# A change to a kernel

A Trainium2 kernel in Tile. Each change is traced through the code before it is run; then its result is given, and at the end why.

## The inputs

From the reference program:

~~~python
D_MODEL = 1024
BATCH = 1
SEQ = 1024
DEPTH = 2
N_MIXERS = 2
N_A_LAYERS = (DEPTH + 1) // 2
N_B_LAYERS = DEPTH // 2
RMS_EPS = 1e-6
LRU_WIDTH = D_MODEL
LRU_HEADS = 4
LRU_BLOCK = LRU_WIDTH // LRU_HEADS
CONV_WIDTH = 4
LRU_C = 8.0
RWKV_HEAD = 64
RWKV_HEADS = D_MODEL // RWKV_HEAD
DECAY_LORA = 64
AAA_LORA = 64
GATE_LORA = 128
RWKV_GN_EPS = 64e-5
MEM_LEN = 256
MEM_HEADS = 4
MEM_HEAD_DIM = D_MODEL // MEM_HEADS
D_FF = 4 * D_MODEL
kernel_name = "hybrid_rglru_rwkv7_memxattn"
~~~

The reference program's inputs, by name, type and shape:

~~~text
x: float32 [1, 1024, 1024]
mem: float32 [1, 256, 1024]
ln_gains: float32 [2, 6, 1024]
mem_norm: float32 [1024]
a_conv_w: float32 [1, 4, 1024]
a_conv_b: float32 [1, 1024]
a_w_in: float32 [1, 1024, 2048]
a_b_in: float32 [1, 2048]
a_gate_w: float32 [1, 2, 4, 256, 256]
a_gate_b: float32 [1, 2, 4, 256]
a_lambda: float32 [1, 1024]
a_w_out: float32 [1, 1024, 1024]
a_b_out: float32 [1, 1024]
b_mu: float32 [1, 6, 1024]
b_w_rkv: float32 [1, 3, 1024, 1024]
b_w0: float32 [1, 1024]
b_w1: float32 [1, 1024, 64]
b_w2: float32 [1, 64, 1024]
b_a0: float32 [1, 1024]
b_a1: float32 [1, 1024, 64]
b_a2: float32 [1, 64, 1024]
b_g1: float32 [1, 1024, 128]
b_g2: float32 [1, 128, 1024]
b_k_k: float32 [1, 1024]
b_k_a: float32 [1, 1024]
b_r_k: float32 [1, 16, 64]
b_gn_g: float32 [1, 1024]
b_gn_b: float32 [1, 1024]
b_w_o: float32 [1, 1024, 1024]
c_w_q: float32 [2, 1024, 1024]
c_w_kv: float32 [2, 1024, 2048]
c_w_o: float32 [2, 1024, 1024]
m_w_up: float32 [2, 1024, 4096]
m_w_down: float32 [2, 4096, 1024]
~~~

## The kernel

This version passes the check below. Parts that the changes do not touch are left out, as marked.

~~~python
from contextlib import ExitStack
import concourse.bass as bass
import concourse.tile as tile
from concourse import mybir
from concourse.masks import make_identity
F32 = mybir.dt.float32
F32R = mybir.dt.float32r
AF = mybir.ActivationFunctionType
ALU = mybir.AluOpType
AX = mybir.AxisListType
PSUM = bass.MemoryType.PSUM
DRAM = bass.MemoryType.DRAM
BUFS = {"u": 38, "wr": 4}
D = 1024
KT = 8
EPS = 1e-6
class Nothing:
    def __getattr__(self, name):
        return self
    def __getitem__(self, key):
        return self
    def __call__(self, *a, **k):
        return self
    def __iter__(self):
        return iter([self, self])
class Net:
    def __init__(self, ctx, tc, I, plan=None):
        self.rec = plan is None
        self.plan = [] if self.rec else plan
        self.taken = self.loaded = self.split_done = 0
        self.raws, self.parts = {}, {}
# ... lines 32 to 34 left out
        if self.rec:
            self.tc = self.nc = self.ctx = Nothing()
            ctx = tc = Nothing()
        else:
            self.tc, self.nc, self.ctx = tc, tc.nc, ctx
        self.cpool = ctx.enter_context(tc.tile_pool(name="cp", bufs=1))
        self.up = ctx.enter_context(tc.tile_pool(name="up", bufs=1))
        self.zp = ctx.enter_context(tc.tile_pool(name="zp", bufs=1))
        self.sp = ctx.enter_context(tc.tile_pool(name="sp", bufs=24))
        self.pstack = None
        self.psum_layout(4, 0)
        self.dp = ctx.enter_context(tc.tile_pool(name="dp", bufs=1, space=DRAM))
# ... lines 47 to 53 left out
    def nm(self, s):
        self.n += 1
        return f"{s}{self.n}"
    def const(self, shape, name):
        return self.cpool.tile(shape, F32, name=name, tag=name)
    def unit(self, dt=F32, tag="u"):
        return self.up.tile([128, 1024], dt, name=self.nm(tag), tag=tag, bufs=BUFS[tag])
    def big(self, dt=F32):
        return self.zp.tile([128, 8, 1024], dt, name=self.nm("z"), tag="z")
    def halves(self, t):
        return t.rearrange("p (h k) t -> p h (k t)", h=2).rearrange("p h (k t) -> p h k t", t=512)
    def small(self, n=4):
        return self.sp.tile([128, 4], F32, name=self.nm("s"), tag="s")[:, :n]
    def psum_layout(self, two, one):
        if self.rec:
            self.pp = self.pq = Nothing()
            return
        if self.pstack is not None:
            self.pstack.close()
        self.pstack = self.ctx.enter_context(ExitStack())
        pool = lambda n, b: self.pstack.enter_context(self.tc.tile_pool(name=self.nm(n), bufs=b, space=PSUM))
        self.pp = pool("pp", two)
        self.pq = pool("pq", one) if one else None
    def psum(self):
        return self.pp.tile([128, 1024], F32, name=self.nm("p"), tag="p")
    def bank(self):
        return self.pq.tile([128, 512], F32, name=self.nm("q"), tag="q")
    def dram(self, shape):
        n = self.nm("d")
        return self.dp.tile(shape, F32, name=n, tag=n)
# ... lines 84 to 86 left out
        def add(name, ap, n):
            rows.append((name, ap.rearrange("a (k p) -> (a k) p", p=128), n * 8))
# ... lines 89 to 109 left out
        def flush():
            nonlocal batch, start
            t = self.unit()
            o = 0
            for ap, n in batch:
                nc.sync.dma_start(t[o:o + n, 0:128], ap)
                o += n
            p = self.psum()
            nc.tensor.transpose(p[:, :o], t[:o, 0:128], self.ident[:o, :o])
            nc.vector.tensor_copy(self.colt[:, start:start + o], p[:, :o])
            start += o
            batch = []
# ... lines 122 to 128 left out
    def col(self, name, k):
        i = self.coli[name] + k
        return self.colt[:, i:i + 1]
    def colv(self, name, n=8):
        i = self.coli[name]
        return self.colt[:, i:i + n]
    def bcast(self, row):
        t = self.unit()
        self.nc.sync.dma_start(t, row.partition_broadcast(128))
        return t
    def split(self, src, h=None, l=None, view=None):
        h = self.unit(F32R) if h is None else h
        l = self.unit(F32R) if l is None else l
        hv, lv = (h, l) if view is None else (view(h), view(l))
        self.nc.scalar.copy(hv, src)
        self.nc.vector.tensor_sub(lv, src, hv)
        return h, l
# ... lines 146 to 162 left out
    def take(self, desc):
# ... lines 164 to 174 left out
        self.advance(i)
        return self.parts.pop(i)
    def advance(self, i):
        while self.split_done < min(self.loaded, i + 1 + self.depth):
            j = self.split_done
            self.parts[j] = self.split(self.raws.pop(j))
            self.split_done += 1
    def wf(self, w, f):
        return self.take(("f", w[:, f * 128:f * 128 + 128]))
    def wk(self, rows):
        return self.take(("k", rows if isinstance(rows, list) else [rows]))
    def mm3(self, o, a, b, first, last):
        ah, al = a
        bh, bl = b
        mm = self.nc.tensor.matmul
        mm(o, ah, bh, start=first, stop=False)
        mm(o, ah, bl, start=False, stop=False)
        mm(o, al, bh, start=False, stop=last)
    def rstd(self, src, junk, n=D, eps=EPS):
        nc = self.nc
        ss = self.small(1)
        nc.scalar.activation(junk, src, AF.Square, accum_out=ss)
        v = self.small(1)
        nc.gpsimd.tensor_scalar(v, ss, 1.0 / n, eps, ALU.mult, ALU.add)
        r = self.small(1)
        nc.gpsimd.tensor_tensor(r, v, self.nhalf[:, :1], ALU.pow)
        return r
    def prenorm_tile(self, x):
        o = self.unit()
        r = self.rstd(x, o)
        self.nc.vector.tensor_scalar(o, x, r, None, ALU.mult)
        return o
    def half(self, n=512):
        m = 1024 // n
        h = [self.unit(F32R) for _ in range(KT // m)]
        l = [self.unit(F32R) for _ in range(KT // m)]
        at = lambda t, k: t[k // m][:, (k % m) * n:(k % m) * n + n]
        return [(at(h, k), at(l, k)) for k in range(KT)]
    def transpose_in(self, xs, g, raw=None):
        nc = self.nc
        n = 128 * len(xs)
        dst = self.half(n)
        for k in range(KT):
# ... lines 218 to 223 left out
            h, l = dst[k]
            nc.scalar.activation(h, o, AF.Copy, scale=gc)
            nc.vector.scalar_tensor_tensor(l, o, gc, h, ALU.mult, ALU.subtract)
            if raw is not None:
                nc.scalar.activation(raw[:, k, :], o, AF.Copy, scale=gc)
        return dst
    def fphase(self, w, fs, x, evac):
        for i in range(0, len(fs), 2):
            pair = fs[i:i + 2]
            ws = [self.wf(w, f) for f in pair]
            ps = [self.psum() for _ in pair]
            for hf in range(2):
                for (wh, wl), p in zip(ws, ps):
                    for k in range(KT):
                        ks = slice(k * 128, k * 128 + 128)
                        s = slice(hf * 512, hf * 512 + 512)
                        self.mm3(p[:, s], (wh[:, ks], wl[:, ks]), x[hf][k],
                                 k == 0, k == KT - 1)
            for f, p in zip(pair, ps):
                evac(f, p)
    def tphase(self, rows, z, post):
        zs = {}
        def zsplit(tt):
            if tt < 8:
                zs[tt] = self.split(z[:, :, tt * 128:tt * 128 + 128], view=lambda t: t.rearrange("p (k t) -> p k t", t=128))
        zsplit(0)
        ws = [self.wk(r) for r in rows]
        zsplit(1)
        for tt in range(8):
            zsplit(tt + 2)
            zh, zl = zs.pop(tt)
            p = self.psum()
            for k in range(KT):
# ... lines 257 to 262 left out
    def tail(self, grow, xsrc, xdst, nextg, raw=None, last=False):
        nc = self.nc
        gb = self.bcast(grow)
        st = {"xs": []}
        xt = []
        rawt = None if raw is None else self.halves(raw)
        def post(tt, src):
            o = self.unit()
# ... lines 271 to 276 left out
            if last:
                return
            st["xs"].append(self.prenorm_tile(x))
            if tt % 4 == 3:
                xt.append(self.transpose_in(st["xs"], nextg, None if raw is None else rawt[:, tt // 4]))
                st["xs"] = []
        return post, xt if raw is None else (rawt, xt)
    def head(self, x, g, raw=None):
        xt = []
        rawt = None if raw is None else self.halves(raw)
        for hf in range(2):
            xs = []
            for i in range(4):
                t = self.unit()
                self.nc.sync.dma_start(t, x[(hf * 4 + i) * 128:(hf * 4 + i) * 128 + 128, :])
                xs.append(self.prenorm_tile(t))
            xt.append(self.transpose_in(xs, g, None if raw is None else rawt[:, hf]))
        return xt if raw is None else (rawt, xt)
    def lncol(self, layer, i):
        return self.coli["ln"] + (layer * 6 + i) * 8
    def rglru_cols(self):
# ... lines 298 to 301 left out
        nc.scalar.activation(a, lam, AF.Abs)
        nc.scalar.activation(a, a, AF.Exp, scale=-1.0)
        nc.scalar.activation(b, a, AF.Ln, bias=1.0)
        nc.vector.tensor_scalar(c, lam, -1.0, 0.0, ALU.mult, ALU.max)
# ... lines 306 to 309 left out
    def rglru(self, xt, post):
# ... lines 311 to 316 left out
        def u_head(hd):
            def evac(f, p):
                k = f - 8
                u = self.unit()
                nc.scalar.activation(u, p, AF.Identity, bias=self.col("b_in", f))
                c = self.unit()
                cw = lambda tap: self.col("conv_w", tap * 8 + k)
                nc.vector.tensor_scalar(c, u, cw(3), self.col("conv_b", k), ALU.mult, ALU.add)
                for s in (1, 2, 3):
                    nc.vector.scalar_tensor_tensor(c[:, s:], u[:, :1024 - s], cw(3 - s), c[:, s:], ALU.mult, ALU.add)
                conv[k] = (c, *self.split(c))
            self.fphase(w_in, [8 + 2 * hd, 9 + 2 * hd], xt, evac)
        def g_head(hd):
            wh, wl = self.take(("g", I["a_gate_w"][0, :, hd]))
            for j in range(2):
                k = 2 * hd + j
                t = []
                for g in range(2):
                    p = self.psum()
                    for hf in range(2):
                        s = slice(hf * 512, hf * 512 + 512)
                        for i in range(2):
                            o = (g * 2 + i) * 256 + j * 128
                            _, ch, cl = conv[2 * hd + i]
                            self.mm3(p[:, s], (wh[:, o:o + 128], wl[:, o:o + 128]), (ch[:, s], cl[:, s]), i == 0, i == 1)
                    y = self.unit()
                    nc.scalar.activation(y, p, AF.Tanh, bias=self.gbh[:, g * 8 + k:g * 8 + k + 1], scale=0.5)
                    t.append(y)
                t1, t2 = t
                sc = self.sp2[:, k:k + 1]
                nc.scalar.activation(t1, t1, AF.Tanh, bias=sc, scale=sc)
                q = self.unit()
                nc.vector.tensor_scalar(q, t1, 1.0, None, ALU.add)
# ... lines 350 to 359 left out
        def y_tiles(fs):
            def evac(f, p):
                y = self.unit()
                nc.scalar.activation(y, p, AF.Gelu_apprx_tanh, bias=self.col("b_in", f))
                ys[f] = y
            self.fphase(w_in, fs, xt, evac)
        def mix(f):
            nc.vector.tensor_mul(z[:, f, :], ys.pop(f), hs.pop(f))
        for hd in range(4):
            u_head(hd)
# ... lines 370 to 376 left out
        def post_b(tt, p):
            t = self.unit()
            nc.vector.tensor_add(t, p, bb)
            post(tt, t)
        w = I["a_w_out"][0]
        self.tphase([w[k * 128:k * 128 + 128, :] for k in range(KT)], z, post_b)
    def memkv(self, layer):
# ... lines 384 to 392 left out
        for q in range(2):
# ... lines 394 to 399 left out
            kt.append(self.split(p))
        ps = [self.psum() for _ in range(2)]
        for k in range(KT):
            wh, wl = self.wk(w[k * 128:k * 128 + 128, 1024:2048])
            for mt in range(2):
                ms = slice(mt * 128, mt * 128 + 128)
                for n in range(2):
                    s = slice(n * 512, n * 512 + 512)
                    self.mm3(ps[mt][:, s], (mt_[k][0][:, ms], mt_[k][1][:, ms]), (wh[:, s], wl[:, s]), k == 0, k == KT - 1)
        vt = [self.split(p) for p in ps]
        return kt, vt
    def xattn(self, layer, xt, post):
        nc, I = self.nc, self.I
        q = {}
        def evac(f, p):
            q[f] = self.split(p)
# ... lines 416 to 418 left out
        def scores(hd, hf):
# ... lines 420 to 434 left out
            for i in range(4):
                s = slice(i * 256, i * 256 + 256)
                nc.scalar.activation(e[:, s], p[:, s], AF.Exp, bias=mx[:, i:i + 1], scale=1.0 / 16.0, accum_out=sm[:, i:i + 1])
            nc.vector.reciprocal(sm, sm)
            for i in range(4):
# ... lines 440 to 442 left out
        def flip(e):
            p = self.psum()
            for mt in range(2):
                for i in range(4):
                    nc.tensor.transpose(p[:, mt * 512 + i * 128:mt * 512 + i * 128 + 128],
                                        e[:, i * 256 + mt * 128:i * 256 + mt * 128 + 128], self.ident)
            return self.split(p)
        def values(hd, hf, pt):
            ph, pl = pt
            p = self.psum()
            for j in range(2):
                c = slice(hd * 256 + j * 128, hd * 256 + j * 128 + 128)
                for mt in range(2):
                    s = slice(mt * 512, mt * 512 + 512)
                    vh, vl = vt[mt]
                    self.mm3(p[:, j * 512:j * 512 + 512], (vh[:, c], vl[:, c]), (ph[:, s], pl[:, s]), mt == 0, mt == 1)
            nc.scalar.copy(z[:, 2 * hd:2 * hd + 2, hf * 512:hf * 512 + 512], p.rearrange("p (j t) -> p j t", t=512))
        steps = [(hd, hf) for hd in range(4) for hf in range(2)]
        es, pts = {}, {}
        for i in range(len(steps) + 2):
            if i < len(steps):
                es[i] = scores(*steps[i])
            if 1 <= i <= len(steps):
                pts[i - 1] = flip(es.pop(i - 1))
            if i >= 2:
                values(*steps[i - 2], pts.pop(i - 2))
        w = I["c_w_o"][layer]
        self.tphase([w[k * 128:k * 128 + 128, :] for k in range(KT)], z, post)
    def mlp(self, layer, xt, acc, post, late=None):
        nc, I = self.nc, self.I
        up, down = I["m_w_up"][layer], I["m_w_down"][layer]
        NC = 16
        def do_up(c):
            out = []
            def evac(f, p):
                r = self.unit()
                nc.scalar.activation(r, p, AF.Relu)
                nc.scalar.activation(r, r, AF.Square)
                out.append(self.split(r))
            self.fphase(up, [2 * c, 2 * c + 1], xt, evac)
            return out
        def do_down(c, r2):
            ws = [self.wk(down[(2 * c + j) * 128:(2 * c + j) * 128 + 128, :]) for j in range(2)]
            for tt in range(8):
# ... lines 487 to 494 left out
                if c == 0:
                    nc.scalar.copy(acc[:, tt, :], p)
                else:
                    nc.vector.tensor_add(acc[:, tt, :], acc[:, tt, :], p)
                if c == NC - 1:
                    post(tt, acc[:, tt, :])
        prev = do_up(0)
        for c in range(NC):
            nxt = do_up(c + 1) if c + 1 < NC else None
            if late is not None and c == NC - 2:
                late()
            do_down(c, prev)
            prev = nxt
LC = 0.5 * 0.6065306597126334
# ... lines 509 to 531 left out
    for h in range(2):
        r = slice(h * 64, h * 64 + 64)
        nc.gpsimd.affine_select(self.mask1[r, 0:64], self.mask1[r, 0:64], pattern=[[1, 64]], base=0,
                                channel_multiplier=-1, compare_op=ALU.is_ge, fill=0.0)
        nc.gpsimd.affine_select(self.mask2[r, :], self.mask2[r, :], pattern=[[1, 64]], base=-1,
                                channel_multiplier=-1, compare_op=ALU.is_ge, fill=0.0)
    self.db = c([128, 256], "db")
    self.pc = c([128, 128], "pc")
    self.ones = c([128, 128], "ones")
    nc.gpsimd.memset(self.ones, 0.0)
    for h in range(2):
        nc.gpsimd.memset(self.ones[h * 64:h * 64 + 64, h * 64:h * 64 + 64], 1.0)
def rwkv_make_mix(self, X, i):
    nc = self.nc
    h = [self.unit(F32R) for _ in range(KT)]
    l = [self.unit(F32R) for _ in range(KT)]
    for k in range(KT):
        m = self.unit()
        mv = m.rearrange("p (h t) -> p h t", h=2)
        nc.scalar.activation(mv, X[:, :, k, :], AF.Copy, scale=self.omu[:, i * 8 + k:i * 8 + k + 1])
        mu = self.col("mu", i * 8 + k)
        nc.vector.scalar_tensor_tensor(mv[:, :, 1:], X[:, :, k, :511], mu, mv[:, :, 1:], ALU.mult, ALU.add)
        nc.vector.scalar_tensor_tensor(m[:, 512:513], X[:, 0, k, 511:512], mu, m[:, 512:513], ALU.mult, ALU.add)
        self.split(m, h[k], l[k])
    return [[(h[k][:, s], l[k][:, s]) for k in range(KT)] for s in (slice(0, 512), slice(512, 1024))]
def rwkv_lora_weights(self, parts):
    nc = self.nc
    raw = self.unit()
    rv = raw.rearrange("p (k c) -> p k c", c=128)
    now, prev = self.unit(), self.unit()
    o = 0
    for w, mu, n in parts:
        cs = slice(o, o + n)
        nc.sync.dma_start(rv[:, :, cs], w.rearrange("(k p) c -> p k c", p=128))
        i = self.coli["mu"] + mu * 8
        for dst, m in ((now, self.omu[:, mu * 8:mu * 8 + 8]), (prev, self.colt[:, i:i + 8])):
            nc.vector.tensor_tensor(dst.rearrange("p (k c) -> p k c", c=128)[:, :, cs], rv[:, :, cs],
                                    m.unsqueeze(2).broadcast_to([128, 8, n]), ALU.mult)
        o += n
    return [self.split(t) for t in (prev, now)]
def rwkv_early(self):
    rwkv_consts(self)
    I = self.I
    return rwkv_lora_weights(self, [(I["b_w1"][0], 1, 64), (I["b_a1"][0], 4, 64)])
def rwkv(self, X, xt, lw_wa, post):
    nc, I = self.nc, self.I
    mm = nc.tensor.matmul
    hgd = self.dram([128, 1024])
    Vd = self.dram([1024, 2, 8, 64])
    MVd = self.dram([16, 128, 8, 128])
    STd = self.dram([16, 128, 8, 128])
    XTd = self.dram([16, 128, 8, 64])
    G1d, G2d = (self.dram([128, 8, 1024]) for _ in range(2))
    rT, Ad, Pd, IPd, PRd = (self.dram([1024, 1024]) for _ in range(5))
    Ld = self.dram([8, 2, 2, 16, 32, 32])
    Xd = self.dram([8, 2, 2, 16, 32, 32])
    Xnd = self.dram([8, 2, 2, 16, 32, 32])
    def lora_in(lw, finish):
        ps = [self.psum() for _ in range(2)]
        for hf in range(2):
            s = slice(hf * 512, hf * 512 + 512)
            for (wh, wl), p in zip(lw, ps):
                for k in range(KT):
                    ks = slice(k * 128, k * 128 + 128)
                    self.mm3(p[:, s], (wh[:, ks], wl[:, ks]), xt[hf][k], k == 0, k == KT - 1)
        sh = self.unit()
        nc.scalar.copy(sh, ps[0])
        hid = self.unit()
        nc.vector.tensor_copy(hid[:, 0:1], ps[1][:, 0:1])
        nc.vector.tensor_add(hid[:, 1:], ps[1][:, 1:], sh[:, :1023])
        finish(hid)
        return hid
    def fin_wa(h):
        nc.scalar.activation(h[0:64, :], h[0:64, :], AF.Tanh)
    def fin_g(h):
        nc.scalar.activation(h, h, AF.Tanh, scale=0.5)
        nc.vector.tensor_scalar(h, h, 0.5, 0.5, ALU.mult, ALU.add)
    hwa = self.split(lora_in(lw_wa, fin_wa))
    lw_g = rwkv_lora_weights(self, [(I["b_g1"][0], 5, 128)])
    hg = lora_in(lw_g, fin_g)
    nc.sync.dma_start(hgd, hg)
    raw = self.unit()
    nc.sync.dma_start(raw[0:64, :], I["b_w2"][0])
    nc.sync.dma_start(raw[64:128, :], I["b_a2"][0])
    wa2 = self.split(raw)
    d01 = self.unit()
    nc.gpsimd.memset(d01, 1.0)
    nc.gpsimd.memset(d01[:, ::64], 0.0)
    xr = rwkv_make_mix(self, X, 0)
    Ps = {}
    def decay(f):
        cs = slice(f * 128, f * 128 + 128)
        c1 = lambda t: t[:, f:f + 1]
        pw, pa = self.psum(), self.psum()
        for p, r in ((pw, slice(0, 64)), (pa, slice(64, 128))):
            for hf in range(2):
                s = slice(hf * 512, hf * 512 + 512)
                self.mm3(p[:, s], (wa2[0][r, cs], wa2[1][r, cs]), (hwa[0][r, s], hwa[1][r, s]), True, True)
        lw = self.unit()
        nc.scalar.activation(lw, pw, AF.Tanh, bias=c1(self.w0h), scale=0.5)
        a = self.unit()
        nc.scalar.activation(a, pa, AF.Tanh, bias=c1(self.a0h), scale=0.5)
        nc.vector.tensor_scalar(lw, lw, -LC, -LC, ALU.mult, ALU.add)
        nc.vector.tensor_scalar(a, a, 0.5, 0.5, ALU.mult, ALU.add)
        nc.sync.dma_start(Ad[cs, :], a)
        cu = self.unit()
        nc.vector.tensor_tensor_scan(cu, d01, lw, 0.0, ALU.mult, ALU.add)
        P = lw
        nc.scalar.activation(P, cu, AF.Exp)
        nc.scalar.activation(cu, cu, AF.Exp, scale=-1.0)
        nc.sync.dma_start(Pd[cs, :], P)
        nc.sync.dma_start(IPd[cs, :], cu)
        nc.gpsimd.tensor_copy(self.pc.rearrange("p (c q) -> p c q", q=8)[:, :, f], P[:, 63::64])
        Ps[f] = P
    def evac_r(f, p):
        t = self.unit()
        nc.scalar.copy(t, p)
        nc.sync.dma_start(rT[f * 128:f * 128 + 128, :], t)
        r = self.unit()
        nc.vector.tensor_mul(r, Ps.pop(f), p)
        nc.sync.dma_start(MVd[:, :, f, 64:128].rearrange("c p t -> p c t"), r.rearrange("p (c t) -> p c t", t=64))
    for f in range(8):
        decay(f)
        self.fphase(I["b_w_rkv"][0, 0], [f], xr, evac_r)
    self.psum_layout(2, 4)
    xk = rwkv_make_mix(self, X, 2)
    mts = {}
    st_k = {}
    ch = lambda t: t.rearrange("p (c t) -> p c t", t=64)
    def prep(f, pk):
        cs = slice(f * 128, f * 128 + 128)
        c1 = lambda t: t[:, f:f + 1]
        P, IP, a, r = (self.unit() for _ in range(4))
        for t, d in ((a, Ad), (r, rT), (P, Pd), (IP, IPd)):
            nc.sync.dma_start(t, d[cs, :])
        kk = self.unit()
        nc.scalar.activation(kk, pk, AF.Copy, scale=self.col("k_k", f))
        kp = self.unit()
        nc.vector.tensor_scalar(kp, a, self.col("k_a", f), c1(self.kam), ALU.mult, ALU.add)
        nc.vector.tensor_mul(kp, kp, pk)
        sq = self.unit()
        nc.scalar.activation(sq, kk, AF.Square)
        nc.vector.scalar_tensor_tensor(r, r, self.col("r_k", f), kp, ALU.mult, ALU.mult)
        at = self.unit()
        nc.vector.scalar_tensor_tensor(ch(at)[:, :, 1:], ch(kk)[:, :, 1:], -1.0, ch(P)[:, :, :63], ALU.mult, ALU.mult)
        nc.vector.tensor_scalar(at[:, ::64], kk[:, ::64], -1.0, None, ALU.mult)
        nc.sync.dma_start(MVd[:, :, f, 0:64].rearrange("c p t -> p c t"), ch(at))
        nc.vector.tensor_mul(a, a, kk)
        nc.vector.tensor_mul(a, a, IP)
        nc.vector.tensor_mul(kp, kp, IP)
        for h in range(2):
            rs = slice(h * 64, h * 64 + 64)
            ob, ok = (0, 64) if h == 0 else (64, 0)
            nc.sync.dma_start(STd[:, rs, f, ob:ob + 64].rearrange("c p t -> p c t"), ch(a)[rs])
            nc.sync.dma_start(STd[:, rs, f, ok:ok + 64].rearrange("c p t -> p c t"), ch(kp)[rs])
        nc.sync.dma_start(PRd[cs, :], r)
        st_k[f] = sq, a, at
    def gram(f):
        sq, a, at = st_k.pop(f)
        ps = self.bank()
        for tt in range(8):
            ts = slice(tt * 128, tt * 128 + 128)
            mm(ps[:, tt * 2:tt * 2 + 2], sq[:, ts], self.ind, start=True, stop=True)
        d2 = self.sp.tile([128, 16], F32, name=self.nm("d2"), tag="d2", bufs=3)
        nc.vector.tensor_scalar(d2.rearrange("p (h t) -> p h t", h=2), ps[:, 0:16].rearrange("p (t h) -> p h t", h=2), 1e-24, None, ALU.max)
        nc.vector.reciprocal(d2, d2)
        for par in range(2):
            for h in range(2):
                nc.sync.dma_start(self.db[h * 64:h * 64 + 64, f * 16 + par * 8:f * 16 + par * 8 + 8],
                                  d2[par * 64:par * 64 + 64, h * 8:h * 8 + 8])
        mt = self.unit()
        dv = self.db[:, f * 16:f * 16 + 16].rearrange("p (a t) -> p t a", a=2)
        for e in range(2):
            pg = self.bank()
            for c in range(8):
                s = slice(c * 64, c * 64 + 64)
                sc = slice(e * 512 + c * 64, e * 512 + c * 64 + 64)
                for h in range(2):
                    rs = slice(h * 64, h * 64 + 64)
                    mm(pg[rs, s], a[rs, sc], at[rs, sc], start=True, stop=True)
            nc.vector.tensor_tensor(mt[:, e * 512:e * 512 + 512].rearrange("p (t a i) -> p t a i", a=2, i=64),
                                    pg.rearrange("p (t a i) -> p t a i", a=2, i=64),
                                    dv[:, e * 4:e * 4 + 4].unsqueeze(3).broadcast_to([128, 4, 2, 64]), ALU.mult)
        for h in range(2):
            for b in range(2):
                rs = slice(h * 64 + b * 32, h * 64 + b * 32 + 32)
                nc.sync.dma_start(Ld[f, h, b].rearrange("c s t -> s c t"), ch(mt)[rs, :, b * 32:b * 32 + 32])
        mts[f] = mt
    def solve(q):
        L = self.unit()
        nc.sync.dma_start(L, Ld[2 * q:2 * q + 2].rearrange("q h b c s t -> (q h b c) (s t)"))
        Lv = L.rearrange("p (s t) -> p s t", t=32)
        xt_ = self.unit()
        nc.gpsimd.memset(xt_, 0.0)
        nc.gpsimd.memset(xt_[:, ::33], 1.0)
        xv_ = xt_.rearrange("p (j t) -> p j t", t=32)
        tmp = self.unit()
        for s in range(31):
            n, m = s + 1, 31 - s
            tv = tmp[:, :n * m].rearrange("p (j t) -> p j t", t=m)
            nc.vector.tensor_tensor(tv, xv_[:, 0:n, s:s + 1].broadcast_to([128, n, m]),
                                    Lv[:, s:s + 1, s + 1:].broadcast_to([128, n, m]), ALU.mult)
            nc.vector.tensor_tensor(xv_[:, 0:n, s + 1:], xv_[:, 0:n, s + 1:], tv, ALU.add)
        nc.vector.tensor_copy(tmp.rearrange("p (s j) -> p s j", j=32), xt_.rearrange("p (j s) -> p s j", s=32))
        nc.sync.dma_start(Xd[2 * q:2 * q + 2].rearrange("q h b c s t -> (q h b c) (s t)"), xt_)
        nc.sync.dma_start(Xnd[2 * q:2 * q + 2].rearrange("q h b c s t -> (q h b c) (s t)"), tmp)
    def merge(q):
        for f in (2 * q, 2 * q + 1):
            XT = self.unit()
            nc.gpsimd.memset(XT, 0.0)
            XN = self.unit()
            xc = ch(XT)
            for h in range(2):
                for b in range(2):
                    rs = slice(h * 64 + b * 32, h * 64 + b * 32 + 32)
                    nc.sync.dma_start(xc[rs, :, b * 32:b * 32 + 32], Xd[f, h, b].rearrange("c s t -> s c t"))
                nc.sync.dma_start(XN[h * 64:h * 64 + 32, 0:512].rearrange("p (c t) -> p c t", t=32),
                                  Xnd[f, h, 0].rearrange("c s t -> s c t"))
            mc = ch(mts.pop(f))
            r0 = [slice(h * 64, h * 64 + 32) for h in range(2)]
            r1 = [slice(h * 64 + 32, h * 64 + 64) for h in range(2)]
            ps = self.bank()
            for c in range(16):
                s = slice(c * 32, c * 32 + 32)
                for h in range(2):
                    mm(ps[r1[h], s], mc[r0[h], c, 32:64], XN[r0[h], s], start=True, stop=True, tile_position=(h * 64, h * 64 + 32))
            for h in range(2):
                nc.scalar.copy(XN[r1[h], 512:1024], ps[r1[h], :])
            ps = self.bank()
            for c in range(16):
                s = slice(c * 32, c * 32 + 32)
                for h in range(2):
                    mm(ps[r0[h], s], XN[r1[h], 512 + c * 32:544 + c * 32], xc[r1[h], c, 32:64],
                       start=True, stop=True, tile_position=(h * 64 + 32, h * 64))
            for h in range(2):
                nc.scalar.copy(xc[r0[h], :, 32:64], ps[r0[h], :].rearrange("p (c t) -> p c t", t=32))
            nc.sync.dma_start(XTd[:, :, f, :].rearrange("c p t -> p c t"), xc)
    def after(f):
        if 0 <= f < 8:
            gram(f)
            if f % 2 == 1:
                solve(f // 2)
        if f >= 3 and f % 2 == 1 and f // 2 - 1 < 4:
            merge(f // 2 - 1)
    for f in range(8):
        self.fphase(I["b_w_rkv"][0, 1], [f], xk, prep)
        after(f - 1)
    xv = rwkv_make_mix(self, X, 3)
    after(7)
    lowr = self.big(F32R)
    raw = self.unit()
    nc.sync.dma_start(raw, hgd)
    hg = self.split(raw, lowr[:, 0, :], lowr[:, 1, :])
    raw = self.unit()
    nc.sync.dma_start(raw, I["b_g2"][0])
    g2 = self.split(raw, lowr[:, 2, :], lowr[:, 3, :])
    def evac_v(f, p):
        cs = slice(f * 128, f * 128 + 128)
        vt = self.unit()
        nc.scalar.copy(vt, p)
        pr = self.unit()
        nc.sync.dma_start(pr, PRd[cs, :])
        vk = self.unit()
        for e in range(2):
            pt = self.bank()
            for i in range(4):
                tt = e * 4 + i
                nc.tensor.transpose(pt[:, i * 128:i * 128 + 128], vt[:, tt * 128:tt * 128 + 128], self.ident)
            nc.scalar.copy(vk[:, e * 512:e * 512 + 512], pt)
        for h in range(2):
            nc.sync.dma_start(Vd[:, h, f, :].rearrange("(t p) i -> p t i", p=128),
                              vk.rearrange("p (t h i) -> p h t i", h=2, i=64)[:, h])
        g1 = self.unit()
        for e in range(2):
            s = slice(e * 512, e * 512 + 512)
            bp = self.bank()
            mm(bp, self.ones, pr[:, s], start=True, stop=True)
            nc.vector.tensor_mul(vt[:, s], vt[:, s], bp)
            gp = self.bank()
            self.mm3(gp, (g2[0][:, cs], g2[1][:, cs]), (hg[0][:, s], hg[1][:, s]), True, True)
            nc.scalar.activation(g1[:, s], gp, AF.Copy, scale=self.col("gn_g", f))
            nc.vector.scalar_tensor_tensor(vt[:, s], vt[:, s], self.col("gn_b", f), gp, ALU.add, ALU.mult)
        for src, dst in ((g1, G1d), (vt, G2d)):
            for h in range(2):
                nc.sync.dma_start(dst[(f % 2) * 64:(f % 2) * 64 + 64, (f // 2) * 2 + h, :], src[h * 64:h * 64 + 64, :])
    for f in range(8):
        self.fphase(I["b_w_rkv"][0, 2], [f], xv, evac_v)
        if f == 0:
            after(9)
    z = self.big()
    svv = lambda t: t.rearrange("p (q h i) -> p q h i", q=8, h=2)
    hr = [slice(0, 64), slice(64, 128)]
    heads = [(q, h) for q in range(4) for h in range(2)]
    cst, gs = {}, [None]
    mvb = [[self.unit()[:, 0:768].rearrange("p (q h w) -> p q h w", q=2, h=2) for _ in range(4)] for _ in range(2)]
    for b in mvb:
        for mv in b:
            for h in range(2):
                nc.gpsimd.memset(mv[hr[1 - h], :, h, :], 0.0)
    def load(c):
        if c >= 16:
            return
        ct = slice(c * 64, c * 64 + 64)
        st, sv, xu = (self.unit() for _ in range(3))
        nc.sync.dma_start(st, STd[c].rearrange("p q t -> p (q t)"))
        pcc = self.pc[:, c * 8:c * 8 + 8].unsqueeze(2)
        mvs = mvb[c % 2]
        for h in range(2):
            nc.sync.dma_start(svv(sv)[hr[1 - h], :, h, :], Vd[ct, h])
        nc.sync.dma_start(xu[:, 0:512].rearrange("p (q t) -> p q t", t=64), XTd[c])
        if c % 2 == 0:
            gs[0] = [self.unit().rearrange("p (k t) -> p k t", t=128) for _ in range(2)]
            for t, d in zip(gs[0], (G1d, G2d)):
                nc.sync.dma_start(t, d[:, :, c * 64:c * 64 + 128])
        cst[c] = dict(st=st, sv=sv, xu=xu, gs=gs[0], mvs=mvs, pcc=pcc, gts=[])
    def load_mv(c):
        if c >= 16:
            return
        mvs, pcc = cst[c]["mvs"], cst[c]["pcc"]
        for g, mv in enumerate(mvs):
            for h in range(2):
                qs = slice(2 * g, 2 * g + 2)
                nc.sync.dma_start(mv[hr[h], :, h, 0:128], MVd[c, hr[h], qs, :])
                if c < 15:
                    nc.gpsimd.tensor_tensor(mv[hr[h], :, h, 128:192], self.id64[hr[h]].unsqueeze(1).broadcast_to([64, 2, 64]),
                                            pcc[hr[h], qs].broadcast_to([64, 2, 64]), ALU.mult)
    def scan_gram(c, groups):
        if c >= 16:
            return
        s = cst[c]
        for g in groups:
            gt = self.unit()[:, 0:768].rearrange("p (q h w) -> p q h w", q=2, h=2)
            pg = self.psum()
            pv = pg.rearrange("p (h x) -> p h x", h=2)[:, :, 0:384].rearrange("p h (q w) -> p q h w", q=2)
            mv = s["mvs"][g]
            for pp in range(2):
                pr = 2 * g + pp
                for h in range(2):
                    mm(pv[:, pp, h, :], s["st"][:, pr * 128:pr * 128 + 128], mv[:, pp, h, :], start=True, stop=True)
            for h in range(2):
                o = hr[1 - h]
                nc.vector.tensor_tensor(gt[o, :, h, 0:64], pv[o, :, h, 0:64],
                                        self.mask2[o].unsqueeze(1).broadcast_to([64, 2, 64]), ALU.mult)
                nc.scalar.copy(gt[hr[h], :, h, 0:64], mv[hr[h], :, h, 0:64])
            nc.vector.tensor_tensor(gt[:, :, :, 64:192], pv[:, :, :, 64:192],
                                    self.mask1.unsqueeze(1).unsqueeze(1).broadcast_to([128, 2, 2, 128]), ALU.mult)
            s["gts"].append(gt)
    def post_chunk(c):
        s = cst.pop(c)
        y = s["y"]
        yv = y[:, 0:512].rearrange("p (q i) -> p q i", i=64)
        y2 = y[:, 512:1024].rearrange("p (q i) -> p q i", i=64)
        b8 = lambda t: t.unsqueeze(2).broadcast_to([128, 8, 64])
        sm = lambda: self.sp.tile([128, 8], F32, name=self.nm("g8"), tag="g8", bufs=8)
        mean, var, rs_ = sm(), sm(), sm()
        nc.vector.tensor_reduce(mean, yv, op=ALU.add, axis=AX.X)
        nc.gpsimd.tensor_scalar(mean, mean, 1.0 / 64, 0.0, ALU.mult, ALU.add)
        nc.vector.tensor_tensor(yv, yv, b8(mean), ALU.subtract)
        nc.scalar.activation(y2, yv, AF.Square)
        nc.vector.tensor_reduce(var, y2, op=ALU.add, axis=AX.X)
        nc.gpsimd.tensor_scalar(var, var, 1.0 / 64, 64e-5, ALU.mult, ALU.add)
        nc.gpsimd.tensor_tensor(rs_, var, self.nhalf[:, :8], ALU.pow)
        nc.vector.tensor_tensor(yv, yv, b8(rs_), ALU.mult)
        return y, s["gs"]
    def flip_out(c, yg):
        y, (g1, g2) = yg
        p = self.bank()
        for q in range(4):
            nc.tensor.transpose(p[:, q * 128:q * 128 + 128], y[:, q * 128:q * 128 + 128], self.ident)
        o = z[:, :, c * 64:c * 64 + 64]
        t = slice((c % 2) * 64, (c % 2) * 64 + 64)
        nc.vector.tensor_mul(o, p.rearrange("p (k t) -> p k t", t=64), g1[:, :, t])
        nc.gpsimd.tensor_add(o, o, g2[:, :, t])
# ... lines 905 to 907 left out
    for h in range(2):
        nc.gpsimd.memset(svv(cst[0]["sv"])[hr[h], :, h, :], 0.0)
    scan_gram(0, range(4))
    pend = None
    for c in range(16):
# ... lines 913 to 917 left out
        dbv = self.db[:, 0:128].rearrange("p (q a t) -> p q a t", a=2, t=8)[:, :, c % 2, c // 2:c // 2 + 1]
        gt_of = lambda q: gts[q // 2][:, q % 2]
        W, U, S, wsb = [], [], [], []
        y = self.unit()
        yp = self.bank()
        Y = yp.rearrange("p (q i) -> p q i", i=64)
        for m in range(2):
# ... lines 925 to 927 left out
            for q, h in heads:
                mm(W[m][hr[h], q, :], gt_of(m * 4 + q)[:, h, 0:64], svv(sv)[:, m * 4 + q, h, :], start=True, stop=True)
            w_ = y[:, 512 + m * 256:768 + m * 256].rearrange("p (q i) -> p q i", i=64)
            nc.scalar.copy(w_, W[m])
            wsb.append(w_)
            for q, h in heads:
                mm(Y[hr[h], m * 4 + q, :], mvs[(m * 4 + q) // 2][:, q % 2, h, 64:128], svv(sv)[:, m * 4 + q, h, :],
                   start=(m == 0 and q == 0), stop=False)
            if c < 15:
                for h in range(2):
                    nc.gpsimd.tensor_tensor(pcs[hr[h], m * 4:m * 4 + 4, :], svv(sv)[hr[h], m * 4:m * 4 + 4, h, :],
                                            pcc[hr[h], m * 4:m * 4 + 4].broadcast_to([64, 4, 64]), ALU.mult)
        load_mv(c + 2)
        scan_gram(c + 1, (0, 1))
        for m in range(2):
            qs = slice(m * 4, m * 4 + 4)
            for q, h in heads:
                mm(U[m][hr[h], q, :], xtc[hr[h], m * 4 + q, :], wsb[m][hr[h], q, :], start=True, stop=True)
            for h in range(2):
                nc.vector.tensor_tensor(svv(sv)[hr[h], qs, h, :], U[m][hr[h]], dbv[hr[h], qs].broadcast_to([64, 4, 64]), ALU.mult)
        scan_gram(c + 1, (2,))
        if c < 15:
            for m in range(2):
                qs = slice(m * 4, m * 4 + 4)
                for q, h in heads:
                    mm(S[m][hr[h], q, :], gt_of(m * 4 + q)[:, h, 128:192], svv(sv)[:, m * 4 + q, h, :], start=True, stop=True)
                for h in range(2):
                    nc.vector.tensor_add(svv(cst[c + 1]["sv"])[hr[h], qs, h, :], pcs[hr[h], qs, :], S[m][hr[h]])
        scan_gram(c + 1, (3,))
        for m in range(2):
            for q, h in heads:
                mm(Y[hr[h], m * 4 + q, :], gt_of(m * 4 + q)[:, h, 64:128], svv(sv)[:, m * 4 + q, h, :], start=False,
                   stop=(m == 1 and q == 3))
        nc.scalar.copy(y[:, 0:512], yp)
        s["y"] = y
# ... lines 963 to 973 left out
def network(net, I, out):
    x = [I["x"][0]] + [net.dram([1024, 1024]) for _ in range(5)] + [out[0]]
    early = []
    g = lambda l, i: I["ln_gains"][l, i]
    xt = net.head(x[0], net.lncol(0, 0))
    post, nxt = net.tail(g(0, 1), x[0], x[1], net.lncol(0, 2))
    net.rglru(xt, post)
    for l in range(2):
# ... lines 982 to 988 left out
        if l == 0:
            post, nxt = net.tail(g(0, 5), x[2], x[3], net.lncol(1, 0), raw=acc)
        else:
            post, nxt = net.tail(g(1, 5), x[5], x[6], None, last=True)
        net.mlp(l, xt, acc, post, (lambda: early.append(rwkv_early(net))) if l == 0 else None)
def kernel(**inputs):
    import numpy as np
# ... lines 996 to 999 left out
    for name in inputs:
        a = np.ascontiguousarray(inputs[name])
        arrays["in_" + name] = a
        I[name] = nc.dram_tensor("in_" + name, a.shape, mybir.dt.from_np(a.dtype), kind="ExternalInput").ap()
    out = nc.dram_tensor("out", (1, 1024, 1024), F32, kind="ExternalOutput").ap()
# ... lines 1005 to 1012 left out
~~~

## The check

Each version is built for the chip and then run in the instruction-level simulator with its race detector on. The run must end, and the outputs must be finite and agree with the reference within bounds. A version can fail by a data race, a semaphore race, a deadlock, NaN or inf, wrong values, a read of memory that it has not written, or a refusal by the build. The simulator fills memory that was never written with NaN and refuses most reads of bytes that still belong to an earlier tile. Tile gives a tile its slot at its first write; tiles of one tag take their slots in the order in which the code first writes them, while other ready work may be reordered; a deadlock over slots is found when the kernel is built.

## Change 1, to the kernel above

~~~diff
--- before.py
+++ after.py
@@ -578,11 +578,10 @@
     mm = nc.tensor.matmul
     hgd = self.dram([128, 1024])
     Vd = self.dram([1024, 2, 8, 64])
-    MVd = self.dram([16, 128, 8, 128])
-    STd = self.dram([16, 128, 8, 128])
     XTd = self.dram([16, 128, 8, 64])
     G1d, G2d = (self.dram([128, 8, 1024]) for _ in range(2))
-    rT, Ad, Pd, IPd, PRd = (self.dram([1024, 1024]) for _ in range(5))
+    rT, Ad, Cd, PRd, MVa, MVr, STb, STk = (self.dram([1024, 1024]) for _ in range(8))
+    Mod = self.dram([8, 2, 32, 16, 32])
     Ld = self.dram([8, 2, 2, 16, 32, 32])
     Xd = self.dram([8, 2, 2, 16, 32, 32])
     Xnd = self.dram([8, 2, 2, 16, 32, 32])
@@ -637,10 +636,8 @@
         cu = self.unit()
         nc.vector.tensor_tensor_scan(cu, d01, lw, 0.0, ALU.mult, ALU.add)
         P = lw
+        nc.sync.dma_start(Cd[cs, :], cu)
         nc.scalar.activation(P, cu, AF.Exp)
-        nc.scalar.activation(cu, cu, AF.Exp, scale=-1.0)
-        nc.sync.dma_start(Pd[cs, :], P)
-        nc.sync.dma_start(IPd[cs, :], cu)
         nc.gpsimd.tensor_copy(self.pc.rearrange("p (c q) -> p c q", q=8)[:, :, f], P[:, 63::64])
         Ps[f] = P
     def evac_r(f, p):
@@ -649,21 +646,23 @@
         nc.sync.dma_start(rT[f * 128:f * 128 + 128, :], t)
         r = self.unit()
         nc.vector.tensor_mul(r, Ps.pop(f), p)
-        nc.sync.dma_start(MVd[:, :, f, 64:128].rearrange("c p t -> p c t"), r.rearrange("p (c t) -> p c t", t=64))
+        nc.sync.dma_start(MVr[f * 128:f * 128 + 128, :], r)
     for f in range(8):
         decay(f)
         self.fphase(I["b_w_rkv"][0, 0], [f], xr, evac_r)
     self.psum_layout(2, 4)
     xk = rwkv_make_mix(self, X, 2)
-    mts = {}
     st_k = {}
     ch = lambda t: t.rearrange("p (c t) -> p c t", t=64)
     def prep(f, pk):
         cs = slice(f * 128, f * 128 + 128)
         c1 = lambda t: t[:, f:f + 1]
-        P, IP, a, r = (self.unit() for _ in range(4))
-        for t, d in ((a, Ad), (r, rT), (P, Pd), (IP, IPd)):
+        a, IP, r = (self.unit() for _ in range(3))
+        for t, d in ((a, Ad), (IP, Cd), (r, rT)):
             nc.sync.dma_start(t, d[cs, :])
+        P = self.unit()
+        nc.scalar.activation(P, IP, AF.Exp)
+        nc.scalar.activation(IP, IP, AF.Exp, scale=-1.0)
         kk = self.unit()
         nc.scalar.activation(kk, pk, AF.Copy, scale=self.col("k_k", f))
         kp = self.unit()
@@ -675,15 +674,12 @@
         at = self.unit()
         nc.vector.scalar_tensor_tensor(ch(at)[:, :, 1:], ch(kk)[:, :, 1:], -1.0, ch(P)[:, :, :63], ALU.mult, ALU.mult)
         nc.vector.tensor_scalar(at[:, ::64], kk[:, ::64], -1.0, None, ALU.mult)
-        nc.sync.dma_start(MVd[:, :, f, 0:64].rearrange("c p t -> p c t"), ch(at))
+        nc.sync.dma_start(MVa[cs, :], at)
         nc.vector.tensor_mul(a, a, kk)
         nc.vector.tensor_mul(a, a, IP)
         nc.vector.tensor_mul(kp, kp, IP)
-        for h in range(2):
-            rs = slice(h * 64, h * 64 + 64)
-            ob, ok = (0, 64) if h == 0 else (64, 0)
-            nc.sync.dma_start(STd[:, rs, f, ob:ob + 64].rearrange("c p t -> p c t"), ch(a)[rs])
-            nc.sync.dma_start(STd[:, rs, f, ok:ok + 64].rearrange("c p t -> p c t"), ch(kp)[rs])
+        nc.sync.dma_start(STb[cs, :], a)
+        nc.sync.dma_start(STk[cs, :], kp)
         nc.sync.dma_start(PRd[cs, :], r)
         st_k[f] = sq, a, at
     def gram(f):
@@ -716,7 +712,7 @@
             for b in range(2):
                 rs = slice(h * 64 + b * 32, h * 64 + b * 32 + 32)
                 nc.sync.dma_start(Ld[f, h, b].rearrange("c s t -> s c t"), ch(mt)[rs, :, b * 32:b * 32 + 32])
-        mts[f] = mt
+            nc.sync.dma_start(Mod[f, h], ch(mt)[h * 64:h * 64 + 32, :, 32:64])
     def solve(q):
         L = self.unit()
         nc.sync.dma_start(L, Ld[2 * q:2 * q + 2].rearrange("q h b c s t -> (q h b c) (s t)"))
@@ -747,14 +743,14 @@
                     nc.sync.dma_start(xc[rs, :, b * 32:b * 32 + 32], Xd[f, h, b].rearrange("c s t -> s c t"))
                 nc.sync.dma_start(XN[h * 64:h * 64 + 32, 0:512].rearrange("p (c t) -> p c t", t=32),
                                   Xnd[f, h, 0].rearrange("c s t -> s c t"))
-            mc = ch(mts.pop(f))
+                nc.sync.dma_start(XN[h * 64:h * 64 + 32, 512:1024].rearrange("p (c t) -> p c t", t=32), Mod[f, h])
             r0 = [slice(h * 64, h * 64 + 32) for h in range(2)]
             r1 = [slice(h * 64 + 32, h * 64 + 64) for h in range(2)]
             ps = self.bank()
             for c in range(16):
                 s = slice(c * 32, c * 32 + 32)
                 for h in range(2):
-                    mm(ps[r1[h], s], mc[r0[h], c, 32:64], XN[r0[h], s], start=True, stop=True, tile_position=(h * 64, h * 64 + 32))
+                    mm(ps[r1[h], s], XN[r0[h], 512 + c * 32:544 + c * 32], XN[r0[h], s], start=True, stop=True, tile_position=(h * 64, h * 64 + 32))
             for h in range(2):
                 nc.scalar.copy(XN[r1[h], 512:1024], ps[r1[h], :])
             ps = self.bank()
@@ -766,18 +762,15 @@
             for h in range(2):
                 nc.scalar.copy(xc[r0[h], :, 32:64], ps[r0[h], :].rearrange("p (c t) -> p c t", t=32))
             nc.sync.dma_start(XTd[:, :, f, :].rearrange("c p t -> p c t"), xc)
-    def after(f):
-        if 0 <= f < 8:
-            gram(f)
-            if f % 2 == 1:
-                solve(f // 2)
-        if f >= 3 and f % 2 == 1 and f // 2 - 1 < 4:
-            merge(f // 2 - 1)
     for f in range(8):
         self.fphase(I["b_w_rkv"][0, 1], [f], xk, prep)
-        after(f - 1)
+        if f:
+            gram(f - 1)
+        if f in (4, 7):
+            solve(f // 2 - 2 + f // 7)
     xv = rwkv_make_mix(self, X, 3)
-    after(7)
+    gram(7)
+    merge(0)
     lowr = self.big(F32R)
     raw = self.unit()
     nc.sync.dma_start(raw, hgd)
@@ -816,8 +809,10 @@
                 nc.sync.dma_start(dst[(f % 2) * 64:(f % 2) * 64 + 64, (f // 2) * 2 + h, :], src[h * 64:h * 64 + 64, :])
     for f in range(8):
         self.fphase(I["b_w_rkv"][0, 2], [f], xv, evac_v)
-        if f == 0:
-            after(9)
+        if f in (0, 2):
+            solve(2 + f // 2)
+        if f in (1, 3, 5):
+            merge(1 + f // 2)
     z = self.big()
     svv = lambda t: t.rearrange("p (q h i) -> p q h i", q=8, h=2)
     hr = [slice(0, 64), slice(64, 128)]
@@ -833,7 +828,11 @@
             return
         ct = slice(c * 64, c * 64 + 64)
         st, sv, xu = (self.unit() for _ in range(3))
-        nc.sync.dma_start(st, STd[c].rearrange("p q t -> p (q t)"))
+        stv = st.rearrange("p (q w t) -> p q w t", q=8, w=2)
+        chunk = lambda d, h: d.rearrange("(q p) t -> p q t", p=128)[hr[h], :, ct]
+        for h in range(2):
+            nc.sync.dma_start(stv[hr[h], :, h, :], chunk(STb, h))
+            nc.sync.dma_start(stv[hr[h], :, 1 - h, :], chunk(STk, h))
         pcc = self.pc[:, c * 8:c * 8 + 8].unsqueeze(2)
         mvs = mvb[c % 2]
         for h in range(2):
@@ -851,7 +850,9 @@
         for g, mv in enumerate(mvs):
             for h in range(2):
                 qs = slice(2 * g, 2 * g + 2)
-                nc.sync.dma_start(mv[hr[h], :, h, 0:128], MVd[c, hr[h], qs, :])
+                for w, d in ((0, MVa), (1, MVr)):
+                    nc.sync.dma_start(mv[hr[h], :, h, w * 64:w * 64 + 64],
+                                      d.rearrange("(q p) t -> p q t", p=128)[hr[h], qs, c * 64:c * 64 + 64])
                 if c < 15:
                     nc.gpsimd.tensor_tensor(mv[hr[h], :, h, 128:192], self.id64[hr[h]].unsqueeze(1).broadcast_to([64, 2, 64]),
                                             pcc[hr[h], qs].broadcast_to([64, 2, 64]), ALU.mult)
~~~

### Trace

1. The hunks, in order.
 - DRAM names: `MVd`, `STd`, `Pd`, `IPd` go; `Cd`, `MVa`, `MVr`, `STb`, `STk` ([1024, 1024]) and `Mod` ([8, 2, 32, 16, 32]) come.
 - `decay`: stores `cu` to `Cd` before the exponentials; `exp(-cu)` is no longer formed there. Tag "u".
 - `evac_r`: `r` goes to `MVr` in plain rows. `mts` goes.
 - `prep`: loads `a`, `IP` (from `Cd`) and `r`, and forms `P` and `IP` by two ACTIVATEs.
 - `prep` stores: `MVa`, `STb`, `STk`, plain rows.
 - `gram`: `Mod[f, h]` takes one off-diagonal block of `mt`; `mt` is no longer kept.
 - `merge`: that block is loaded into `XN[..., 512:1024]` and used as the stationary operand.
 - `after` goes; `gram`, `solve` and `merge` are called directly with new index formulas.
 - `load`: `st` filled by four DMAs from `STb`/`STk`.
 - `load_mv`: two DMAs per (g, h) from `MVa`/`MVr`.

2. Writers and readers of the renamed DRAM tiles. `Cd` rows are written for f = 0..7 in `decay`, and `prep(f)` reads `Cd[cs, :]` after that loop. `MVr` is written whole by `evac_r`; `MVa`, `STb` and `STk` whole by `prep` over eight f; all are read in the scan. `Mod[f, h]` is written in `gram(f)` for both h and read in `merge`. No old name is left in the printed code after the diff. These tiles close, subject to each `gram(f)` running before its `merge`.

3. `decay` in place. `P = lw`; the scan reads `lw` and writes `cu`; the DMA reads `cu`; `nc.scalar.activation(P, cu, AF.Exp)` writes over `lw` after the scan's read. Does the store to `Cd` see the raw sum? Yes, since nothing rewrites `cu` afterwards. A DMA's order comes from its completion semaphore, which Tile generates from tracked accesses.

4. `prep`. `P = exp(IP)` is traced before `IP = exp(-IP)`, on one engine, and the tracker sees the write-after-read on `IP`. `P` must hold exp(+cu) for `at` and `IP` exp(-cu) for `a` and `kp`; both do. First-write order of tag "u" is a, IP, r, P, all written without waiting on a later one of the four. The `mts` holding is gone, so fewer units stay live than before. No cycle over slots follows from these lines.

5. Layout of `st`. The old `STd` had, for h = 0, `a` in columns 0:64 and `kp` in 64:128, swapped for h = 1. New: `stv[hr[h], :, h, :]` takes `STb` and `1 - h` takes `STk`, with `q=8, w=2`, t = 64, 1024 columns in all. For c = 5, `ct` = 320:384, so `chunk` is [64, 8, 64], matching the destination. The SBUF side steps partitions only in dim 0, as the Trainium skill's DMA page requires. Values agree.

6. Layout of `mv`. Old columns 0:64 were `at`, 64:128 were `r`; the new pair (0, `MVa`), (1, `MVr`) gives the same. For g = 3, `qs` = 6:8, shape [64, 2, 64] on both sides. Closed.

7. `merge` operands. `XN[h*64 : h*64+32, 512:1024]` is loaded with `Mod[f, h]`, the same block as the old `mc[r0[h], c, 32:64]`: [32, 16, 32] viewed as 512 columns. The stationary slice `512 + c*32 : 544 + c*32` ends at 1024 for c = 15. Stationary and moving both start at partition h*64, matching the row of `tile_position`. The following `nc.scalar.copy(XN[r1[h], 512:1024], ...)` writes other partitions, so the block is not overwritten early. Closed.

8. Call order, k loop, by hand: `if f: gram(f - 1)`, then `if f in (4, 7): solve(f // 2 - 2 + f // 7)`.
 - f = 1, 2, 3: gram 0, 1, 2.
 - f = 4: gram 3; the argument is 2 - 2 + 0 = 0, so solve(0). Its `Ld[0:2]` was written by gram 0 and 1.
 - f = 5, 6: gram 4, 5.
 - f = 7: gram 6; the argument is 3 - 2 + 1 = 2, so solve(2), reading `Ld[4:6]`, which grams 4 and 5 wrote.
 After the loop: gram(7), merge(0). merge(0) reads `Xd[0]`, `Xd[1]`, written by solve(0).

9. v loop: `if f in (0, 2): solve(2 + f // 2)` gives solve(2) at f = 0 and solve(3) at f = 2. `if f in (1, 3, 5): merge(1 + f // 2)` gives merge(1), merge(2), merge(3). The solves run are therefore 0, 2, 2, 3. Is solve(1) reached anywhere? The removed `after` called it for f = 3 (`solve(f // 2)`), and no remaining line has argument 1. Precedence check on f = 7: `//` binds before `-` and `+`, so 3 - 2 + 1 = 2, not 1.

10. Consequence. merge(1) runs f = 2 and 3 and reads `Xd[f, h, b]` and `Xnd[f, h, 0]`. Those tiles are written only in `solve(q)` at `2 * q:2 * q + 2`, so rows 2 and 3 need q = 1. Rows 0:2 and 4:8 are written (4:6 twice), so the tiles have their memory, but rows 2 and 3 have no writer in any schedule. The DMA `xc[rs, :, b * 32:b * 32 + 32]` from `Xd[2, h, b]` reads bytes never written, which the simulator holds as NaN.

11. Does anything earlier hide it or stop the run first? The second solve(2) writes the same values, with its write-after-write tracked by Tile. The `memset` of `XT` is overwritten by that DMA. If the copy were let through, the NaN would enter both matmuls of `merge`, then `XTd`, `xu`, the U product and the scan state. The same root could thus be reported as E.

12. Weighing. Layout, aliasing, slots and new operands close. The certain fault on every schedule is the missing solve(1): merge(1) loads rows 2 and 3 of `Xd` and `Xnd`, never written. The forecast is a failure met first at that read of unwritten memory, with NaN further on as the other face of the same fault.

Verdict before the run: it reads memory that it has not written, or goes out of bounds (chance of passing: 3 in 100).

### Result

The version produced NaN or inf.

~~~text
NonfiniteError: d1311_9014 has 16384 nan elements, 100%
~~~

## Trying a fix

Steps 9 and 10 found this fault. The 16384 elements of `d1311_9014`, 100% NaN, match one unwritten slice `Xd[f, h, b]` or `Xnd[f, h, 0]`, 16*32*32, read in merge(1). The repair must supply solve(1); correcting the k-loop argument also removes the duplicate solve(2).

~~~diff
--- before.py
+++ after.py
@@ -768,5 +768,5 @@
             gram(f - 1)
         if f in (4, 7):
-            solve(f // 2 - 2 + f // 7)
+            solve(f // 2 - 2)
     xv = rwkv_make_mix(self, X, 3)
     gram(7)
~~~

The argument becomes 0 at f = 4 and 1 at f = 7, so the solves are 0, 1, 2, 3, each once. solve(1) reads `Ld[2:4]`, written by gram(2) and gram(3), and precedes merge(1). The number of tile allocations and their order stay the same, so no new slot demand arises. The remaining risk is a fault in the new scan layouts that the NaN hid; the printed shapes and indices make that unlikely. Chance of passing: 93 in 100.

The patched version passed the check.

By the printed calls, with `solve(1)` at f = 7, all four solves come before the merges that read them, and the run shows that nothing hidden behind the NaN fails the check; the patched version was not run on a chip. The patch cures the fault: it supplies the missing write. It gives up only the duplicate `solve(2)`, and the new layouts and schedule stay.

## Why change 1 failed

The rule comes from the code: `solve(q)` alone writes `Xd` and `Xnd`, two rows of f per call, so every q from 0 to 3 has to run before the merge of that q. Before the change, `after(f)` called `solve(f // 2)` at each odd f from 1 to 7, which covered all four.

A chip would be harmed too (not run): by the code, `merge(1)` would use whatever bytes those DRAM rows held.

The trace in hindsight. Step 9 decided it by listing the solves, and step 10 followed the gap to the unwritten rows; the result and the repair bear out both. The verdict named the wrong kind of report: it expected a read of unwritten memory, with NaN only further on (step 12), where the check reported NaN.

Step 11 is false in "The `memset` of `XT` is overwritten by that DMA": the loads cover only the diagonal blocks, 32 of every 64 columns on each partition, so half of `XT` keeps its zeros until the later copy fills part of it.

The patched version settles the doubts about the new layouts of `st`, `mv` and `XN`, as far as the simulator goes. Steps 8 to 10 rest on printed lines; step 11's path from `xu` to the U product runs through `xtc`, which is likely set in left-out lines.

To carry over. When a helper's calls are rescheduled through an index formula, evaluate the formula at every trip and check that the arguments cover every row the later readers load, each before its reader.
